# A change to a kernel

A Trainium2 kernel in raw Bass. Each change is traced through the code before it is run; then its result is given, and at the end why.

## The inputs

From the reference program:

~~~python
D_MODEL = 1024
BATCH = 1
SEQ = 512
DEPTH = 2
N_META = 16
BLOCK_Q = 128
MIX_WIDTH = D_MODEL // 2
V_HEAD_DIM = 64
MLA_HEADS = MIX_WIDTH // V_HEAD_DIM
QK_NOPE_DIM = 64
QK_ROPE_DIM = 32
QK_HEAD_DIM = QK_NOPE_DIM + QK_ROPE_DIM
Q_LORA_RANK = 3 * D_MODEL // 8
KV_LORA_RANK = D_MODEL // 4
ROPE_BASE = 10000.0
CONV_WIDTH = MIX_WIDTH
CONV_K = 3
S5_WIDTH = MIX_WIDTH
S5_GROUP = 16
S5_GROUPS = S5_WIDTH // S5_GROUP
S5_STATE = 64
N_BRANCH = 3
D_FF = 128 * ((8 * D_MODEL // 3 + 127) // 128)
ALPHA = (2.0 * DEPTH) ** 0.25
BETA = (8.0 * DEPTH) ** -0.25
LN_EPS = 1e-5
RMS_EPS = 1e-6
IN_SPLITS = (Q_LORA_RANK, KV_LORA_RANK, QK_ROPE_DIM, CONV_WIDTH, CONV_WIDTH, CONV_WIDTH, S5_WIDTH, N_BRANCH * D_MODEL)
D_IN = sum(IN_SPLITS)
kernel_name = "hybrid_mla_shortconv_s5_deepnorm_macaron"
~~~

The reference program's inputs, by name, type and shape:

~~~text
x: float32 [1, 512, 1024]
meta: float32 [16, 1024]
ffn1_w_gate: float32 [2, 1024, 2816]
ffn1_w_up: float32 [2, 1024, 2816]
ffn1_w_down: float32 [2, 2816, 1024]
ln1_g: float32 [2, 1024]
ln1_b: float32 [2, 1024]
w_in: float32 [2, 1024, 5792]
mla_q_norm_g: float32 [2, 384]
mla_w_uq: float32 [2, 384, 768]
mla_kv_norm_g: float32 [2, 256]
mla_w_ukv: float32 [2, 256, 1024]
mla_w_o: float32 [2, 512, 1024]
conv_w: float32 [2, 3, 512]
conv_b: float32 [2, 512]
conv_w_out: float32 [2, 512, 1024]
s5_a_re: float32 [2, 32, 64]
s5_a_im: float32 [2, 32, 64]
s5_log_dt: float32 [2, 32]
s5_b_re: float32 [2, 32, 64, 16]
s5_b_im: float32 [2, 32, 64, 16]
s5_c_re: float32 [2, 32, 16, 64]
s5_c_im: float32 [2, 32, 16, 64]
s5_d: float32 [2, 32, 16]
s5_w_glu: float32 [2, 512, 512]
s5_b_glu: float32 [2, 512]
s5_w_out: float32 [2, 512, 1024]
w_o: float32 [2, 1024, 1024]
ln2_g: float32 [2, 1024]
ln2_b: float32 [2, 1024]
ffn2_w_gate: float32 [2, 1024, 2816]
ffn2_w_up: float32 [2, 1024, 2816]
ffn2_w_down: float32 [2, 2816, 1024]
ln3_g: float32 [2, 1024]
ln3_b: float32 [2, 1024]
~~~

## The kernel

This version passes the check below. Parts that the changes do not touch are left out, as marked.

~~~python
import numpy as np
import concourse.bass as bass
from concourse import mybir
from contextlib import ExitStack
P = 128
D_MODEL, SEQ, DEPTH, N_META = 1024, 512, 2, 16
L = SEQ + N_META
HALF = L // 2
TB = 3
SUM_AT = 272
MIX = D_MODEL // 2
HEADS, NOPE, ROPE, VDIM = 8, 64, 32, 64
# ... lines 13 to 19 left out
KD, NF, MT = D_MODEL // P, D_FF // P, MIX // P
TC = 8
NC = L // TC
# ... lines 23 to 76 left out
PC_GB, PC_D = 69, 73
PC_N = 77
# ... lines 79 to 84 left out
class Span:
    def __init__(self, first, blocks):
        self.half, self.blocks = (L - first) // 2, blocks
        self.tok = self.half // blocks
        self.all = slice(first, L)
        self.halves = [slice(first, first + self.half), slice(first + self.half, L)]
# ... lines 91 to 99 left out
    def done(self, ins):
        ins.then_inc(self.sem, 1)
        self.n += 1
        self.wait()
# ... lines 104 to 116 left out
def build(nc, t):
# ... lines 118 to 121 left out
    with ctx:
        UNIT = L * 4
        base = (nc.sbuf_base + 31) // 32 * 32
        ctx.enter_context(nc.sbuf_tensor("arena", [P, ARENA_WORDS], f32))
# ... lines 126 to 143 left out
        U = lambda k: m0 + k * UNIT
# ... lines 145 to 152 left out
        par, _ = new("par", [P, PC_N])
# ... lines 154 to 166 left out
        cl_at = end(TC * 2 * 512)
# ... lines 168 to 172 left out
        cl = at("s5_out", [P, TC, 2, 512], f32, cl_at)
        lfS = at("s5_in_states", [P, 2, PAIRS, GROUP, TC], f32, end(2 * PAIRS * GROUP * TC))
# ... lines 175 to 177 left out
        ug = at("s5_u", [P, TC, MT, NC], f32, U(0))
# ... lines 179 to 191 left out
        back = at("s5_back", [P, 4, HALF], f32, U(10))
        K = at("s5_toeplitz", [P, MT, TC, P], f32, lfT_at)
        yh = at("s5_y_hi", [P, MT, L], f32r, U(41))
        yl = at("s5_y_lo", [P, MT, L], f32r, U(45))
# ... lines 196 to 213 left out
        ghf, yhf, ohf, shf, mhf = (v.bitcast(f32) for v in (gh, yh, oh, sh, mh))
        kvh3, kvl3 = (v[:, 0:2 * L].rearrange("p (k t) -> p k t", k=2) for v in (kvh, kvl))
        ps = ctx.enter_context(nc.psum_tensor("ps", [P, 8, 512], f32))
        pair = lambda k, sp=EVERY: ps[:, 2 * k:2 * k + 2, 0:sp.half]
        two = lambda ap: ap.rearrange("p (h t) -> p h t", h=2)
        HALVES = [slice(0, HALF), slice(HALF, L)]
        def edge(b, j):
            bank, c0 = (1, EDGE_AT) if j == NQ - 1 else (2 + (NQ * b + j) % 2, j * P)
            return ps[0:EDGE, bank, c0:c0 + min(QT[j][1], 32)]
        def sem(name):
            return ctx.enter_context(nc.semaphore(name))
# ... lines 225 to 234 left out
        dve_step, passed = sem("dve_step"), sem("passed")
# ... lines 236 to 250 left out
        k_zero, k_ready, k_taken, y_ready, y_taken, gelu_done, yh_done, y_split = (
            sem("k_zero"), sem("k_ready"), sem("k_taken"), sem("y_ready"), sem("y_taken"), sem("gelu_done"),
            sem("yh_done"), sem("y_split"))
# ... lines 254 to 350 left out
        def _(pool):
# ... lines 352 to 364 left out
            def root(l, which, h):
                sp = norm_span(l * 3 + which)
                pool.wait_ge(ln_var, (l * 3 + which) * 2 + (h + 1))
                v = tok_root[0:sp.tok, h, 0:sp.blocks]
                pool.tensor_tensor(v, v, minus_half[0:sp.tok, :].to_broadcast([sp.tok, sp.blocks]),
# ... lines 370 to 401 left out
        def _(pe):
# ... lines 403 to 477 left out
            def layer_norm_sums(n, h):
                pe.wait_ge(ln_sums, n * 3 + (h + 3))
                sp = norm_span(n)
                for src, bank in ((stat[:, 1], 4 + h), (stat[:, 2], 6 + h)):
                    for j in range(sp.blocks):
                        t0 = sp.halves[h].start + j * sp.tok
                        ins = nc.tensor.matmul(ps[0:sp.tok, bank, SUM_AT + j:SUM_AT + j + 1], src[:, t0:t0 + sp.tok],
                                               ones[:, 0:1], start=True, stop=True)
                    ins.then_inc(ln_stat, 1)
            def spread(n, h, src, bank):
                sp = norm_span(n)
                for j in range(sp.blocks):
                    ins = nc.tensor.transpose(ps[:, bank, j * sp.tok:(j + 1) * sp.tok],
                                              src[0:sp.tok, h, j:j + 1].to_broadcast([sp.tok, P]), ident[0:sp.tok, 0:sp.tok])
# ... lines 492 to 499 left out
            def last_tiles(l, which, c, hi, lo, nk):
# ... lines 501 to 503 left out
                for h in range(2):
                    for d in range(WHOLE, KD):
# ... lines 506 to 512 left out
                        for p, (w, x) in enumerate(((w_hi, hi), (w_hi, lo), (w_lo, hi))):
# ... lines 514 to 517 left out
                            for k in range(nk):
                                ins = nc.tensor.matmul(ps[:, bank, 0:sp.half], w[:, s, k * P:(k + 1) * P],
# ... lines 520 to 576 left out
            def turn_inputs(l, n):
# ... lines 578 to 582 left out
                for k in range(4):
                    ins = nc.tensor.transpose(ps[:, 4 + n % 4, k * P:(k + 1) * P],
# ... lines 585 to 599 left out
            def s5_states_in(l):
                pe.wait_ge(u_stacked, l * 128 + 128)
                pe.wait_ge(lf_taken, l * 8 + 8)
                for m in range(MT):
                    pe.wait_ge(m1_taken, l * (N_M1 - 1) + (STATES_AT + m + 1))
                    for ri in range(2):
                        for q in range(4):
                            for g in range(2):
                                p = 4 * m + q
                                ins = nc.tensor.matmul(ps[64 * g:64 * g + 64, 2 * m + ri, q * NC:(q + 1) * NC],
# ... lines 610 to 634 left out
            def s5_toeplitz(l):
                pe.wait_ge(cl_ready, l + 1)
                for m in range(MT):
                    for q in range(4):
                        p = 4 * m + q
                        for ri in range(2):
                            ins = nc.tensor.matmul(ps[32 * q:32 * q + 32, 2 + m, 0:TC * 32],
# ... lines 642 to 645 left out
            def s5_outputs(l):
# ... lines 647 to 649 left out
                for m in range(MT):
                    a = 2 * (m % 2)
                    if m >= 2:
                        pe.wait_ge(y_taken, l * MT + (m - 1))
                    for j in range(TC):
                        for bank, (lo, up) in enumerate(((0, 4), (4, 8))):
# ... lines 656 to 658 left out
                            nc.tensor.matmul(ps[:, a + bank, (s0 - lo) * NC:4 * NC], K[:, m, j, :],
                                             ug[:, s0 - j:up - j, m, :], start=j == 0, stop=False,
                                             skip_group_check=True)
                    for s in range(TC):
                        for ri in range(2):
                            for q in range(4):
                                p = 4 * m + q
                                ins = nc.tensor.matmul(
                                    ps[32 * q:32 * q + 32, a + s // 4, (s % 4) * NC:(s % 4 + 1) * NC],
                                    cl[:, s, ri, p * 32:(p + 1) * 32], X[:, ri, p, :],
                                    start=False, stop=ri == 1, skip_group_check=True)
                    ins.then_inc(y_ready, 1)
            def glu(l):
                pe.wait_ge(conv_taken, l * 3 * MT + 3 * MT)
                by_tiles(l, [pair(k) for k in GLU_PAIR], B_GLU, yh, yl, y_split, l * MT, nk=MT,
                         free=[None, None, (y_taken, l * MT + MT - 1), (y_taken, l * MT + MT)])
            def values(l):
                pe.wait_ge(lat_ready, l * 5 + 5)
                for k in range(2):
# ... lines 678 to 680 left out
                    for i in range(NQ):
                        if k == 0 and i % 2 == 0:
                            pe.wait_ge(glu_sig, l * MT + (1, 2, 3)[i // 2])
                        tok = slice(k * L + i * P, k * L + (i + 1) * P)
                        for n, (x, w) in enumerate(((kvh, w_hi), (kvl, w_hi), (kvh, w_lo))):
                            ins = nc.tensor.matmul(ps[:, V_BANK[i], :], x[:, tok], w[:, s, 0:HEADS * VDIM],
# ... lines 687 to 693 left out
            def heads(l):
# ... lines 695 to 717 left out
                def scores(h0, b, j):
# ... lines 719 to 722 left out
                    if j < NQ - 1:
                        ins = nc.tensor.matmul(ps[0:nq, j % 2, 0:q0 + nq], qT[0:QKD, b, q0:q0 + nq],
                                               kT[0:QKD, b, 0:q0 + nq], start=True, stop=True)
                    else:
                        for h in range(2):
                            ins = nc.tensor.matmul(ps[0:nq, h, 0:HALF], qT[0:QKD, b, q0:q0 + nq],
                                                   kT[0:QKD, b, h * HALF:(h + 1) * HALF], start=True, stop=True)
                    ins.then_inc(s_done, 1)
                def transposes(h0, b, j):
# ... lines 732 to 735 left out
                    for k in range(j):
                        nc.tensor.transpose(ps[:, 2 + buf, k * P:(k + 1) * P], pr[:, buf, k * P:(k + 1) * P], ident[:])
# ... lines 738 to 747 left out
                def values_sum(h0, b, parts=(0, 1)):
                    for k in range(NQ):
                        k0, nk = KT[k]
                        for part in parts:
# ... lines 752 to 756 left out
                            ins = nc.tensor.matmul(
                                ps[64 * part:64 * part + 64, 4 + 2 * b + part, q0 - first:end - first],
# ... lines 759 to 842 left out
            for n in range(WARM):
                nc.tensor.matmul(ps[:, 7, 0:P], ones[:], ones[:], start=True, stop=True)
# ... lines 845 to 859 left out
        def _(act):
# ... lines 861 to 889 left out
            def norm_tile(l, which, k, h):
# ... lines 891 to 896 left out
                if h == 0:
                    ACTV(xh[:, k, sp.halves[0]], ps[:, 1 + 2 * (k % 2), 0:sp.half], ACT.Identity,
                         bias=par[:, col:col + 1]).then_inc(ln_hi, 1)
                    return
                ACTV(z[:, k, sp.halves[1]], z[:, k, sp.halves[1]], ACT.Identity, bias=par[:, col:col + 1]).then_inc(ln_out[1], 1)
# ... lines 902 to 905 left out
            def norm_out(l, which, k):
                col = PC_LN + which * 16 + 8 + k
                sp = norm_span(l * 3 + which)
                if which == 2:
# ... lines 910 to 913 left out
                    ACTV(z[:, k, sp.halves[0]], ps[:, 1 + 2 * (k % 2), 0:sp.half], ACT.Identity,
                         bias=par[:, col:col + 1]).then_inc(ln_out[0], 1)
# ... lines 916 to 977 left out
            def take_turned(l, n):
                act.wait_ge(lf_turned, l * 8 + (n + 1))
                ACTV(lfT[:, n % 2, 4 * (n // 2):4 * (n // 2) + 4],
                     ps[:, 4 + n % 4, :].rearrange("p (q n) -> p q n", q=4)).then_inc(lf_taken, 1)
            def take_toeplitz(l):
                wait_apart(act, k_zero, l + 1)
                for m in range(MT):
                    act.wait_ge(k_ready, l * MT + (m + 1))
                    for q in range(4):
                        r = slice(32 * q, 32 * q + 32)
                        ACTV(K[r, m, :, r], ps[r, 2 + m, 0:TC * 32].rearrange("p (j o) -> p j o", j=TC)).then_inc(k_taken, 1)
# ... lines 989 to 1007 left out
            for l in range(DEPTH):
# ... lines 1009 to 1011 left out
                act.dma_start(par[:], t["par"][ds(l, 1)].rearrange("a p c -> (a p) c")).then_inc(par_in, 16)
# ... lines 1013 to 1016 left out
                for n in range(N_M1):
                    c = B_M1 + n
                    if n == MT:
                        wait_apart(act, m1_taken, l * (N_M1 - 1) + (MT + 4))
                        for qg in range(8):
                            act.dma_start(u8[:, qg].rearrange("p m c -> p (m c)"),
                                          ug[GROUP * qg:GROUP * (qg + 1)].rearrange("h s m c -> h s (m c)")
# ... lines 1024 to 1032 left out
                    if n < MT:
                        for h in range(2):
                            out = ug[:, :, n, h * HC:(h + 1) * HC]
                            ins = ACTV(out, src[:, h].rearrange("p (c s) -> p s c", s=TC))
# ... lines 1037 to 1047 left out
                for m in range(MT):
                    act.wait_ge(y_taken, l * MT + (m + 1))
                    ACTV(ug[:, :, m], ug[:, :, m], ACT.Gelu_apprx_tanh).then_inc(gelu_done, 1)
# ... lines 1051 to 1054 left out
                for m in range(MT):
# ... lines 1056 to 1059 left out
                    ACTV(two(stat[:, m]), pair(GLU_PAIR[m]), ACT.Sigmoid,
                         bias=par[:, PC_GB + m:PC_GB + m + 1]).then_inc(glu_sig, 1)
                for k in range(2):
                    round_ahead(l, B_V + k)
                for k in range(NQ):
                    act.wait_ge(v_done, l * NQ + (k + 1))
                    ACTV(V[:, k], ps[:, V_BANK[k], :]).then_inc(v_taken, 1)
# ... lines 1067 to 1080 left out
                def exps(i, b, j):
# ... lines 1082 to 1086 left out
                    src, dst = (ps[0:nq, j % 2, 0:q0 + nq], pr[0:nq, buf, 0:q0 + nq]) if j < NQ - 1 else (
# ... lines 1088 to 1090 left out
                def copy_t(i, b, j):
# ... lines 1092 to 1094 left out
                    if j:
                        ACTV(PT[:, 0:j, q0:q0 + P], ps[:, bank, 0:j * P].rearrange("p (k q) -> p k q", q=P))
                    w = min(nq, 32)
                    ACTV(PT[0:EDGE, j, j * P:j * P + EDGE], edge(b, j)[:, w - EDGE:w]).then_inc(pt_done, 1)
                def take_o(i, b):
                    wait_apart(act, pv_done, 2 * (l * HEADS) + i * 4 + 2 * (b + 1))
                    for part in range(2):
                        first, end = PV_AT[part:part + 2]
                        ins = ACTV(olf[64 * b:64 * b + 64, ds(i, 1), first:end].rearrange("p a t -> p (a t)"),
                                   ps[64 * part:64 * part + 64, 4 + 2 * b + part, 0:end - first])
# ... lines 1105 to 1154 left out
        def _(dve):
            tt, ts, stt = nc.vector.tensor_tensor, nc.vector.tensor_scalar, nc.vector.scalar_tensor_tensor
            MUL, ADD, SUB = ALU.mult, ALU.add, ALU.subtract
# ... lines 1158 to 1160 left out
            def split_tile(st, hi, lo, rest, after=None):
                st.done(ts(hi, rest, 1.0, None, MUL))
                return tt(lo, rest, hi.bitcast(f32), SUB)
            def layer_norm(l, which, st, scale, bd):
# ... lines 1165 to 1167 left out
                def take(k):
                    dve.wait_ge(chunk_done, done_at(l, bd + k))
                    ins = stt(two(z[:, k, sp.all]), pair(k % 2, sp), scale, two(z[:, k, sp.all]), MUL, ADD)
                    follow(ins, z_taken, t0 + (k + 3))
                def add_tile(k):
                    st.done(tt(pair(2, sp), pair(2, sp), two(z[:, k, sp.all]), ADD))
                def add_square(k, square):
                    dve.wait_ge(ln_square, n * 12 + square)
                    st.done(tt(pair(3, sp), pair(3, sp), two(stat[:, 3 + k % 2, sp.all]), ADD))
                def take_half(k, h):
# ... lines 1178 to 1182 left out
                    ins = stt(z[:, k, cols], ps[:, HALF_BANK[h][k - WHOLE], 0:sp.half], scale, z[:, k, cols], MUL, ADD)
                    follow(ins, z_half[h], n * 4 + (k - 3) + 4 * h)
                    total = ps[:, 4 + h, 0:sp.half]
                    st.done(tt(total if k < KD - 1 else stat[:, 1, cols], total, z[:, k, cols], ADD))
                def add_half_square(k, h, square):
                    cols, total = sp.halves[h], ps[:, 6 + h, 0:sp.half]
                    dve.wait_ge(ln_square, n * 12 + square)
                    return tt(total if k < KD - 1 else stat[:, 2, cols], total, stat[:, 3 + k % 2, cols], ADD)
                if which == 1:
                    take(0)
                    take(1)
                dve.wait_ge(ln_stat, n * 5 + 3)
                st.done(ts(pair(3, sp), pair(2, sp), 1.0 / (2 * P), None, MUL))
                for k in range(KD):
                    ins = tt(two(z[:, k, sp.all]), two(z[:, k, sp.all]), pair(3, sp), SUB)
                follow(ins, ln_dev, n + 1)
                if which != 1:
                    take(0)
                st.done(ts(pair(2, sp), two(z[:, 0, sp.all]), 1.0, None, MUL))
                if which != 1:
                    take(1)
                add_tile(1)
                for k in (2, 3):
                    take(k)
# ... lines 1207 to 1215 left out
                def tail(h):
                    cols = sp.halves[h]
                    mean, root = ps[:, 4 + h, 0:sp.half], ps[:, 6 + h, 0:sp.half]
                    scaled = lambda k: z[:, k, cols] if h else ps[:, 1 + 2 * (k % 2), 0:sp.half]
                    sums, squares = (ps[0:sp.tok, b + h, SUM_AT:SUM_AT + sp.blocks] for b in (4, 6))
                    m_, v_, t_ = (v[0:sp.tok, h, 0:sp.blocks] for v in (tok_mean, tok_root, tok_tmp))
                    dve.wait_ge(ln_stat, n * 5 + (4 + 2 * h))
                    follow(ts(m_, sums, 1.0 / D_MODEL, None, MUL), ln_mean, n * 2 + (h + 1))
                    st.done(tt(t_, m_, m_, MUL))
                    dve.wait_ge(ln_stat, n * 5 + (5 + 2 * h))
                    st.done(stt(v_, squares, 1.0 / D_MODEL, t_, MUL, SUB))
                    ts(v_, v_, LN_EPS / ALPHA ** 2, None, ADD).then_inc(ln_var, 1)
                    dve.wait_ge(ln_wide, n * 4 + (2 * h + 3))
                    dev = lambda k: tt(z[:, k, cols], z[:, k, cols], mean, SUB)
# ... lines 1230 to 1237 left out
                    for k in range(KD + 1):
                        if k < KD:
# ... lines 1240 to 1245 left out
                            stt(scaled(k), z[:, k, cols], par[:, col:col + 1], root, MUL, MUL).then_inc(ln_scaled, 1)
                        if k + 3 < KD:
                            st.done(dev(k + 3))
                        if k and h == 0 and n < 3 * DEPTH - 1:
                            dve.wait_ge(ln_hi, m * KD + k)
                            col = PC_LN + which * 16 + k - 1
                            stt(xl[:, k - 1, cols], scaled(k - 1), par[:, col + 8:col + 9],
                                xhf[:, k - 1, cols], ADD, SUB).then_inc(x_ready[h], 1)
# ... lines 1254 to 1260 left out
            def layer_norm_shift(sp):
                tt(about[:, sp.all], z[:, 0, sp.all], z[:, 1, sp.all], ADD).then_inc(ln_sums, 1)
            def ffn(l, b0, w, st):
                sp = stream(l) if w else EVERY
                for part, ((f0, nf), at_) in enumerate(zip(PARTS, PART_AT)):
                    bu, bd = b0 + at_, b0 + at_ + 2 * nf
                    t0 = takes_at(l, 2 * w, part)
                    for f in range(nf):
# ... lines 1269 to 1273 left out
                        st.done(ts(gh[:, f, sp.all], glf[:, f, sp.all], 1.0, None, MUL))
                        tt(gl[:, f, sp.all], glf[:, f, sp.all], ghf[:, f, sp.all], SUB).then_inc(hid_done, 1)
                        if w == 0:
                            tables_beside(l, part, f, st)
                        if w == 1 and part == 0:
                            for k in ((f,), (f, f + 2))[f >= 4]:
                                cols = sp.halves[0]
                                tt(z[:, k, cols], xhf[:, k, cols], xlf[:, k, cols], ADD)
# ... lines 1282 to 1285 left out
                    for d in range(KD):
                        dve.wait_ge(chunk_done, done_at(l, bd + d))
                        ins = stt(two(z[:, d, sp.all]), pair(d % 2, sp), 0.5 / ALPHA, two(z[:, d, sp.all]), MUL, ADD)
# ... lines 1289 to 1311 left out
            def s5_angles(l, st):
# ... lines 1313 to 1316 left out
                st.done(ts(q(5), q(4), TWO_PI_INV, ROUND, MUL, ADD))
                st.done(ts(q(5), q(5), ROUND, None, SUB))
                for c in (PI_A, PI_B, PI_C):
                    st.done(stt(q(4), q(5), -c, q(4), MUL, ADD))
                ts(q(4), q(4), SIN_MAX, -SIN_MAX, ALU.min, ALU.max).then_inc(trig_in, 1)
            def s5_turn(l, st):
# ... lines 1323 to 1325 left out
                st.done(ts(q(7), q(7), -2.0, 1.0, MUL, ADD))
# ... lines 1327 to 1329 left out
                for k in range(3):
# ... lines 1331 to 1335 left out
                    tt(re, q(8), q(9), SUB)
                    st.done(ts(im, q(10), 2.0, None, MUL))
                    mag = up
            def s5_coefficients(l, st):
# ... lines 1340 to 1342 left out
                st.done(tt(q(8), q(8), q(9), ADD))
                st.done(ts(q(8), q(8), -0.5, 1.5, MUL, ADD))
# ... lines 1345 to 1348 left out
                st.done(tt(q(5), q(5), q(8), ADD))
                nc.vector.reciprocal(q(5), q(5))
                st.done(ts(q(8), s5lam[:, 0], -1.0, None, ADD))
# ... lines 1352 to 1355 left out
                tt(q(3), q(3), q(4), ADD)
                st.done(tt(q(6), q(6), q(7), SUB))
                tt(s5cf[:, 0], q(3), q(5), MUL)
                tt(s5cf[:, 1], q(6), q(5), MUL)
                st.done(ts(q(11), q(8), 1.0, None, MUL))
                dve.wait_ge(b_in, l * 32 + 32)
            def cmul(st, out, ar, ai, br, bi, n):
# ... lines 1363 to 1369 left out
                tt(out[0], f(p4[0]), f(p4[1]), SUB)
                st.done(tt(out[1], f(p4[2]), f(p4[3]), ADD))
# ... lines 1372 to 1374 left out
            def in_step(l, j, st):
# ... lines 1376 to 1379 left out
                br, bi = own if j == 0 else [lfS[:, n, :, :, TC - j] for n in range(2)]
                cmul(st, [lfS[:, n, :, :, TC - 1 - j] for n in range(2)], each(s5lam[:, 0], GROUP),
                     each(s5lam[:, 1], GROUP), br, bi, GROUP)
                if j == TC - 1:
                    dve.sem_inc(lf_ready, 1)
            def turn_step(l, d, st):
                wr, wi = turns
                if d == 0:
                    dve.memset(wr[:, :, 0:1], 1.0)
                    dve.memset(wi[:, :, 0:1], 0.0)
                    for n in range(2):
                        ins = ts(turns[n][:, :, 1], turn[:, n], 1.0, None, MUL)
# ... lines 1392 to 1398 left out
            def out_step(l, j, st):
                if j == 1:
                    dve.wait_ge(c_in, l * 16 + 16)
                    st.done(ts(cl[:, 0, 1], cl[:, 0, 1], -1.0, None, MUL))
# ... lines 1403 to 1410 left out
                tt(cl[:, j, 0], p4[0], p4[1], ADD)
                st.done(tt(cl[:, j, 1], p4[2], p4[3], SUB))
                if j == TC - 1:
                    dve.sem_inc(cl_ready, 1)
            def conv_tile(l, m, st):
# ... lines 1416 to 1421 left out
                taken(ts(two(stat[:, 0]), there(0), 1.0, None, MUL), 0)
                taken(tt(two(conv_u[:, 2:]), two(stat[:, 0]), there(1), MUL), 1)
                tap = lambda j: par[:, PC_CW + 4 * j + m:PC_CW + 4 * j + m + 1]
                st.done(ts(stat[:, 0], conv_u[:, 2:], tap(2), par[:, PC_CB + m:PC_CB + m + 1], MUL, ADD))
                for j in (1, 0):
                    st.done(stt(stat[:, 0], conv_u[:, j:j + L], tap(j), stat[:, 0], MUL, ADD))
                taken(tt(two(zlf[:, m]), two(stat[:, 0]), there(2), MUL), 2)
                split_tile(st, zh[:, m], zl[:, m], zlf[:, m]).then_inc(conv_done, 1)
            def scan_begin(l, st):
                dve.wait_ge(x_ready[1], l * 24 + 16)
                dve.memset(decays[:, :, 0:1], 0.0)
                ts(decays[:, :, 1:NC], decay[:].unsqueeze(2).to_broadcast([P, PAIRS, NC - 1]), 1.0, None, MUL)
                st.done(dve.memset(X[:, :, :, 0:1].rearrange("p r q c -> p (r q) c"), 0.0))
                N = NC - 1
                t2 = [stat[:, n, 0:4 * N].rearrange("p (q c) -> p q c", q=4) for n in range(2)]
                for m in range(MT):
                    dve.wait_ge(f_ready, l * MT + (m + 1))
                    fr, fi = (ps[:, 2 * m + n, 0:4 * NC].rearrange("p (q c) -> p q c", q=4)[:, :, 0:N] for n in range(2))
                    wr, wi = (v[:, 4 * m:4 * m + 4, 1:NC] for v in turns)
                    gr, gi = (X[:, n, 4 * m:4 * m + 4, 1:NC] for n in range(2))
                    tt(gr, fr, wr, MUL)
                    tt(t2[0], fi, wi, MUL)
                    tt(gi, fi, wr, MUL)
                    follow(tt(t2[1], fr, wi, MUL), f_taken, l * MT + (m + 1))
                    tt(gr, gr, t2[0], ADD)
                    ins = tt(gi, gi, t2[1], SUB)
                    st.done(ins)
            def scan(l, st):
                for n in range(2):
                    y = X[:, n].rearrange("p q c -> p (q c)")
                    ins = nc.vector.tensor_tensor_scan(y, decays[:].rearrange("p q c -> p (q c)"), y, 0.0, MUL, ADD)
                st.done(ins)
            def scan_turned_back(l, m, st):
                a, b, c, d = (back[:, n] for n in range(4))
                wr, wi = (v[:, 4 * m:4 * m + 4].rearrange("p q c -> p (q c)") for v in turns)
                yr, yi = (X[:, n, 4 * m:4 * m + 4].rearrange("p q c -> p (q c)") for n in range(2))
                tt(a, yr, wr, MUL)
                tt(b, yi, wi, MUL)
                tt(c, yr, wi, MUL)
                st.done(tt(d, yi, wr, MUL))
                tt(yr, a, b, SUB)
                ins = tt(yi, c, d, ADD)
                if m < MT - 1:
                    st.done(ins)
                else:
                    follow(ins, scan_done, l + 1)
                    dve.memset(K[:], 0.0).then_inc(k_zero, 1)
            def latent_sums(l, st):
                for n, (src, k1, m0_) in enumerate(((cqf, 3, MT), (kvf, 2, MT + 3))):
                    for k in range(k1):
                        dve.wait_ge(m1_taken, l * (N_M1 - 1) + (m0_ + k + 5))
                        dst = stat[:, 3 + n] if k == 0 else stat[:, 0]
                        ins = tt(dst, src[:, k], src[:, k], MUL)
                        if k:
                            st.done(ins)
                            ins = tt(stat[:, 3 + n], stat[:, 3 + n], stat[:, 0], ADD)
                        if k < k1 - 1:
                            st.done(ins)
                    ins.then_inc(rms_sums, 1)
                dve.wait_ge(chunk_done, done_at(l, B_M1 + N_M1 - 1))
                src = pair((N_M1 - 1) % 4)
                tt(two(kr[64:96]), src[64:96], two(rope_cos[64:96]), MUL)
                follow(tt(two(stat[64:96, 2]), src[96:128], two(rope_sin[96:128]), MUL), kr_taken, l + 1)
                tt(kr[64:96], kr[64:96], stat[64:96, 2], ADD).then_inc(kr_done, 1)
            def latent_stats(l):
                dve.wait_ge(rms_stat, l * 2 + 2)
                for n, width in enumerate((QR, KVR)):
                    ins = ts(two(stat[:, 3 + n]), pair(2 + n), 1.0 / width, RMS_EPS, MUL, ADD)
                ins.then_inc(rms_taken, 1)
            def latents_begin(l, st):
                for v in (kvh, kvl):
                    dve.memset(v[:, 2 * L:2 * L + P].bitcast(f32), 0.0)
                dve.wait_ge(rms_sd, l + 1)
                for n in range(2):
                    ins = nc.vector.reciprocal(stat[:, 3 + n], stat[:, 3 + n])
                st.done(ins)
            def latent_tiles(l, n, st):
                src, hi, lo, k1, col = ((cqf, cqh, cql, 3, PC_QG), (kvf, kvh3, kvl3, 2, PC_KG))[n]
                for k in range(k1):
                    g = par[:, col + k:col + k + 1]
                    st.done(tt(src[:, k], src[:, k], stat[:, 3 + n], MUL))
# ... lines 1503 to 1520 stand in the diff
                    tt(tok(slf[:, m]), gelu, tok(stat[:, m]), MUL).then_inc(glu_out, 1)
            def heads(l, st):
                scale = QKD ** -0.5
                at_head = lambda i, b: l * HEADS + i * 2 + b
                def rope_q(i, b):
                    dve.wait_ge(chunk_done, done_at(l, B_HEAD + 4 * b) + i * 8)
                    src = pair(3 - b)
                    tt(two(qT[64:96, b]), src[64:96], two(rope_cos[64:96]), MUL)
                    follow(tt(two(stat[64:96, 1 + b]), src[96:128], two(rope_sin[96:128]), MUL),
                           q_turned, at_head(i, b) + 1)
                    tt(qT[64:96, b], qT[64:96, b], stat[64:96, 1 + b], ADD).then_inc(q_ready, 1)
                def row_max(i, b, j):
                    q0, nq = QT[j]
                    col = NQ * b + j
                    dve.wait_ge(s_done, at_head(i, b) * NQ + (j + 1))
                    if j < NQ - 1:
                        diag, row, ax = ps[0:nq, j % 2, q0:q0 + nq], ps[0:nq, j % 2, 0:q0 + nq], AX.X
                    else:
                        diag, row, ax = ps[:, 1, q0 - HALF:L - HALF], pair(0), AX.XY
                    st.done(tt(diag, diag, mask[0:nq, 0:nq], ADD))
                    st.done(nc.vector.tensor_reduce(small[0:nq, 0, col:col + 1], row, ax, ALU.max))
                    ts(small[0:nq, 1, col:col + 1], small[0:nq, 0, col:col + 1], -scale, None,
                       MUL).then_inc(nb_ready, 1)
                def normalise(i, b, j):
                    q0, nq = QT[j]
                    col, buf = NQ * b + j, (NQ * b + j) % 2
                    dve.wait_ge(p_exp, at_head(i, b) * NQ + (j + 1))
                    st.done(nc.vector.reciprocal(small[0:nq, 3, col:col + 1], small[0:nq, 2, col:col + 1]))
                    n = q0 + nq
                    ts(pr[0:nq, buf, 0:n], pr[0:nq, buf, 0:n], small[0:nq, 3, col:col + 1], None,
                       MUL).then_inc(p_ready, 1)
                def take_branch(i, b):
                    dve.wait_ge(conv_sig, at_head(i, b) + 1)
                    dve.wait_ge(chunk_done, done_at(l, B_HEAD + 4 * b + 3) + i * 8)
                    sp = stream(l)
                    dst = mlf[:, ds(i * 2 + b, 1), sp.all].rearrange("p a (h t) -> p (a h) t", h=2)
                    stt(dst, two(stat[:, 0, sp.all]), 1.0, pair(3 - b, sp), ADD, MUL).then_inc(conv_mul, 1)
                def head(i, b, i_next, last=False):
                    row_max(i, b, 0)
                    row_max(i, b, 1)
                    normalise(i, b, 0)
                    normalise(i, b, 1)
                    row_max(i, b, 2)
                    row_max(i, b, 3)
                    normalise(i, b, 2)
                    normalise(i, b, 3)
                    row_max(i, b, 4)
                    take_branch(i, b)
                    normalise(i, b, 4)
                    if not last:
                        rope_q(i_next, 1 - b)
                dve.wait_ge(glu_out, l * MT + MT)
                for k in range(NQ - 1):
                    dve.memset(PT[:, k, k * P:k * P + EDGE], 0.0)
                rope_q(0, 0)
                with loop(dve, 0, HEADS // 2 - 1) as i:
                    st.enter(i, 30)
                    head(i, 0, i)
                    head(i, 1, i + 1)
                    st.leave(HEADS // 2 - 1)
                head(HEADS // 2 - 1, 0, HEADS // 2 - 1)
                head(HEADS // 2 - 1, 1, 0, last=True)
            def split_branches(l, st):
                for m in range(MT):
                    st.done(ts(sh[:, m], slf[:, m], 1.0, None, MUL))
                    tt(sl[:, m], slf[:, m], shf[:, m], SUB).then_inc(s_split, 1)
                dve.wait_ge(o_done, l * HEADS + HEADS)
                for m in range(MT):
                    st.done(ts(oh[:, m], olf[:, m], 1.0, None, MUL))
                    tt(ol[:, m], olf[:, m], ohf[:, m], SUB).then_inc(o_split, 1)
            def merge(l, st):
                sp = stream(l)
                with loop(dve, 0, KD // 2) as i:
                    st.enter(i, 6)
                    for b in range(2):
                        k = ds(i * 2 + b, 1)
                        flat = lambda ap: ap[:, k, sp.all].rearrange("p a t -> p (a t)")
                        for r in range(2):
                            n = 2 * b + r
                            dve.wait_ge(gate_sig, l * 2 * KD + i * 4 + (n + 3))
                            dve.wait_ge(chunk_done, done_at(l, B_MERGE + 2 * n + 1) + i * 8)
                            ins = stt(two(stat[:, 2, sp.all]), two(stat[:, n % 2, sp.all]), 1.0,
                                      pair(2 * (n % 2) + 1, sp), ADD, MUL)
                            follow(ins, merge_mul, l * 2 * KD + i * 4 + (n + 3))
                            st.done(tt(flat(mlf), flat(mlf), stat[:, 2, sp.all], ADD))
                        tt(flat(z), flat(xhf), flat(xlf), ADD)
                        st.done(ts(flat(mh), flat(mlf), 1.0, None, MUL))
                        tt(flat(ml), flat(mlf), flat(mhf), SUB).then_inc(mix_done, 1)
# ... lines 1609 to 1617 left out
            ts(ones_hi[:], ones[:], 1.0, None, MUL).then_inc(ones_set, 1)
            dve.wait_ge(table_set, 1)
            for h in range(2):
                for k in range(KD):
# ... lines 1622 to 1625 left out
                    ts(xh[:, k, HALVES[h]], z[:, k, HALVES[h]], 1.0, None, MUL).then_inc(first_hi, 1)
                    dve.wait_ge(first_hi, h * KD + k + 1)
                    tt(xl[:, k, HALVES[h]], z[:, k, HALVES[h]], xhf[:, k, HALVES[h]], SUB).then_inc(x_ready[h], 1)
# ... lines 1629 to 1659 left out
def _layout(inp):
# ... lines 1661 to 1669 left out
    a["par"] = np.ascontiguousarray(np.concatenate(cols, 2))
# ... lines 1671 to 1706 left out
~~~

## The check

Each version is built for the chip and then run in the instruction-level simulator with its race detector on. The run must end, and the outputs must be finite and agree with the reference within bounds. A version can fail by a data race, a semaphore race, a deadlock, NaN or inf, wrong values, a read of memory that it has not written, or a refusal by the build. The simulator fills memory that was never written with NaN and refuses most reads of bytes that still belong to an earlier tile. The race detector takes semaphore waits and drains, with what follows from them, as order. Queue order serves between TensorE's matmuls and transposes, except in the row-tile case below; on another engine it does not order a compute instruction's write after an earlier compute instruction's read, whatever the distance. It also counts as data races, when nothing orders them, two engines on one PSUM bank and 32-partition quadrant, reads included; two matmuls from different row tiles of one tiling mode into one bank and quadrant; and two Pool instructions in which different Q7 cores both read or both write the same 16 partitions, the cores being counted from each operand's start partition. A wait on an engine's compute instruction covers its earlier compute instructions. Most reads of SBUF or PSUM bytes last written under another tensor's name are refused, padding included.

## Change 1, to the kernel above

~~~diff
--- before.py
+++ after.py
@@ -1503,18 +1503,25 @@
                     st.done(ts(hi[:, k], src[:, k], g, None, MUL))
                     stt(lo[:, k], src[:, k], g, hi[:, k].bitcast(f32), MUL, SUB).then_inc(lat_ready, 1)
             def s5_outputs(l, st):
-                for m in range(MT):
-                    dve.wait_ge(y_ready, l * MT + (m + 1))
-                    half = lambda ap: ap.rearrange("p (h s) c -> p h s c", h=2)
+                half = lambda ap: ap.rearrange("p (h s) c -> p h s c", h=2)
+                tok = lambda ap: ap.rearrange("p (c s) -> p c s", s=TC)
+                def take(m):
                     stt(half(ug[:, :, m]), half(ug[:, :, m]), par[:, PC_D + m:PC_D + m + 1],
                         ps[:, 2 * (m % 2):2 * (m % 2) + 2, 0:HALF].rearrange("p h (s c) -> p h s c", s=TC // 2),
                         MUL, ADD).then_inc(y_taken, 1)
-                tok = lambda ap: ap.rearrange("p (c s) -> p c s", s=TC)
-                for m in range(MT):
+                def split_gelu(m):
                     dve.wait_ge(gelu_done, l * MT + (m + 1))
                     gelu = ug[:, :, m].rearrange("p s c -> p c s")
                     st.done(ts(tok(yh[:, m]), gelu, 1.0, None, MUL))
                     tt(tok(yl[:, m]), gelu, tok(yhf[:, m]), SUB).then_inc(y_split, 1)
+                for m in range(MT - 1):
+                    dve.wait_ge(y_ready, l * MT + (m + 1))
+                    take(m)
+                dve.wait_ge(y_ready, l * MT + MT)
+                split_gelu(0)
+                take(MT - 1)
+                for m in range(1, MT):
+                    split_gelu(m)
                 for m in range(MT):
                     dve.wait_ge(glu_sig, l * MT + (m + 1))
                     gelu = ug[:, :, m].rearrange("p s c -> p c s")
~~~

### Trace

1. The diff has one hunk, inside the VectorE function `s5_outputs(l, st)`.
 - `half` and `tok` move to the top. They are pure views.
 - `take(m)` is the old first loop's body without its wait: it reads and writes `ug[:, :, m]`, reads `par` and PSUM banks 2*(m%2) and 2*(m%2)+1, and increments `y_taken`.
 - `split_gelu(m)` is the old second loop's body: it waits `gelu_done`, reads `ug[:, :, m]`, writes `yh[:, m]` and `yl[:, m]`, and increments `y_split`.
 - The new order is take 0, 1, 2; wait `y_ready` at l*4+4; split 0; take 3; split 1, 2, 3. The `glu_sig` loop after it is untouched.

2. Values for l=0. VectorE waits `y_ready` 1, then take(0) gives `y_taken` 1. It waits 2, then take(1) gives 2. It waits 3, then take(2) gives 3. It waits 4, then split_gelu(0) waits `gelu_done` 1 and gives `y_split` 1. take(3) gives `y_taken` 4. Splits 1, 2, 3 wait `gelu_done` 2, 3, 4 and give `y_split` 2, 3, 4. For l=1 the same happens with 4 added: `y_ready` 5 to 8, `y_taken` 5 to 8. The totals per layer are 4 and 4, as before, and each semaphore still has one incrementing engine. `take(m)` has no wait of its own, but each call is preceded by one at m+1 or more, take(3) by l*4+4. The counts agree.

3. Can the new wait for `gelu_done` ahead of take(3) close a cycle? ScalarE runs `act.wait_ge(y_taken, l * MT + (m + 1))` and then the gelu of m. Gelu 0 needs `y_taken` 1, which take(0) has already issued. ScalarE then blocks at gelu 3 for `y_taken` 4; by then `gelu_done` is 3, so VectorE's wait for 1 is met. TensorE at m=2 waits `y_taken` 1 and at m=3 waits `y_taken` 2. Both come from takes issued before VectorE waits `y_ready` 4, so `y_ready` 4 arrives. No ring forms in the printed lines. ScalarE's lines just before the gelu loop are left out, but take(0), take(1) and take(2) are issued exactly as before.

4. Can `glu` on TensorE block the chain? It is called with `y_split` from l*MT, and its fourth tile is guarded by `(y_taken, l * MT + MT)`. take(3) waits only for `y_ready` 4, whose increment belongs to `s5_outputs` on TensorE, and split_gelu(0) waits only for ScalarE. Neither waits for a glu matmul, so TensorE may sit on `y_split` 2 while VectorE goes on.

5. Does split_gelu(0) now write `yh` at U(41) and `yl` at U(45) over something still in use? Tables such as `K`, `cl` and `X` have placements partly left out, so an overlap cannot be excluded by address. The old order reached this write after `y_ready` 4 and `gelu_done` 1. The new order has `dve.wait_ge(y_ready, l * MT + MT)` directly before `split_gelu(0)`, and the call itself waits `gelu_done` 1. `ins.then_inc(y_ready, 1)` sits on the last matmul of m=3, and matmuls complete in program order, so every read of `K`, `cl`, `X` and `ug` by `s5_outputs` is over. The foreign waits ahead of the first `yh` write are the same set as before.

6. What of VectorE's own earlier reads, which queue order does not cover on this engine? Everything up to take(0) is covered: `y_taken` 1 is met by take(0), ScalarE waits on it, and VectorE waits on that gelu. Reads by take(1) and take(2) have no such cover, but they touch `ug`, `par` and PSUM. `ug` spans TC*MT*NC = 8*4*66 = 2112 words, which is 4 units, U(0) to U(4), against U(41) onwards. `par` comes from `new` and holds live parameters for the whole layer. Neither is under `yh` or `yl`.

7. take(3) now follows split_gelu(0) on the same queue. It writes `ug[:, :, 3]`, while the split read `ug[:, :, 0]`. In `[P, TC, MT, NC]` these are word ranges s*264+198 to s*264+263 and s*264 to s*264+65, which are disjoint. Gelus 1 and 2 on ScalarE may run beside take(3) on slices 1 and 2, also disjoint. Within the split, `st.done(ts(...))` orders the `yh` write before the subtraction reads `yhf`, and `gelu_done` 1 orders ScalarE's in-place write before both reads. For splits 1 to 3, `gelu_done` m+1 does the same.

8. The real new overlap is in PSUM. `y_split` 1 now fires before take(3), so TensorE may start glu tile 0 while VectorE reads banks 2 and 3. The PSUM page of the Trainium skill makes two engines on one bank and quadrant a collision, whatever the columns. Which pair does tile 0 use? `GLU_PAIR` is defined in a line left out. The guards are `free=[None, None, (y_taken, l * MT + MT - 1), (y_taken, l * MT + MT)]`. A count of 3 frees banks 0 and 1 after take(2), and a count of 4 frees banks 2 and 3 after take(3). That fits tiles three and four being pairs 0 and 1, leaving pairs 2 and 3, banks 4 to 7, for the first two. Tile 0 would then be apart from banks 2 and 3.

9. Are banks 4 to 7 free that early? Earlier VectorE readers of those banks, such as the scan's takes and `latent_stats`, are printed as functions whose call sites are left out. If issued before take(0), they are covered by TensorE's own wait on `y_taken` 1. `conv_taken` is waited at the head of `glu`. Those facts do not depend on take(3). Finishing tile 0 needs all four slices of `yh`, hence `y_split` 4, which is issued after take(3).

10. Does the early `y_split` let TensorE read unfinished data? It is incremented by the `yl` subtraction of slice m, after the `yh` write has been waited for. The inner waits of `by_tiles` are left out; its arguments show the base l*MT and a per-slice count. Slice order 0 to 3 is unchanged, so a count of k still means slices below k.

11. Operands: `take` has one PSUM input and one SBUF tensor input, as before; shapes are unchanged. `tok` and `half` are defined ahead of every use, the `glu_sig` loop included. The number of `st.done` calls is unchanged, so the step counter stays consistent.

12. Weighing: no deadlock, wrong count or new overlap in SBUF was found. The riskiest new access is take(3)'s read of banks 2 and 3 beside glu tile 0. It is closed by the `free` list, which ties those banks to `(y_taken, l * MT + MT)` on the fourth tile; the unseen `GLU_PAIR` leaves some doubt. The `yh` and `yl` writes are closed by the wait on `y_ready` l*MT+MT placed before split_gelu(0). The forecast is that this version passes.

Verdict before the run: it passes the check (chance of passing: 88 in 100).

### Result

The version passed the check. It also gave the right result on a Trainium2 chip.

## Why change 1 passed

A near version failed with a data race:

~~~text
RaceCondition: Single-core race (core 0)
READ(s5_out_79) without proper synchronization with prior op WRITE(s5_y_hi_100) which is DVE instruction #531, but this READ is only synchronized with DVE instructions through #529.
Prior Instruction I-21649 : DVE TensorScalarPtr wait:S[gelu_done]>=1 out=[dt.float32r@s5_y_hi_100_set:[[2112, 128], [1, 528]]] in=[dt.float32@s5_u_85_set:[[2112, 128], [1, 66], [264, 8]], 1] op0=AluOpType.mult reverse0=False op1=AluOpType.bypass reverse1=False apply_transpose=False is_tensor_scalar_addr=False is_scalar_tensor_tensor=False is_tensor_tensor_scan=False negate_second_output=False  update:S[dve_step]++1
[cut]
~~~

From that version to this one:

~~~diff
--- before.py
+++ after.py
@@ -1506,15 +1506,21 @@
                 half = lambda ap: ap.rearrange("p (h s) c -> p h s c", h=2)
                 tok = lambda ap: ap.rearrange("p (c s) -> p c s", s=TC)
-                for m in range(MT + 1):
-                    if m < MT:
-                        dve.wait_ge(y_ready, l * MT + (m + 1))
-                        stt(half(ug[:, :, m]), half(ug[:, :, m]), par[:, PC_D + m:PC_D + m + 1],
-                            ps[:, 2 * (m % 2):2 * (m % 2) + 2, 0:HALF].rearrange("p h (s c) -> p h s c", s=TC // 2),
-                            MUL, ADD).then_inc(y_taken, 1)
-                    if m:
-                        dve.wait_ge(gelu_done, l * MT + m)
-                        gelu = ug[:, :, m - 1].rearrange("p s c -> p c s")
-                        st.done(ts(tok(yh[:, m - 1]), gelu, 1.0, None, MUL))
-                        tt(tok(yl[:, m - 1]), gelu, tok(yhf[:, m - 1]), SUB).then_inc(y_split, 1)
+                def take(m):
+                    stt(half(ug[:, :, m]), half(ug[:, :, m]), par[:, PC_D + m:PC_D + m + 1],
+                        ps[:, 2 * (m % 2):2 * (m % 2) + 2, 0:HALF].rearrange("p h (s c) -> p h s c", s=TC // 2),
+                        MUL, ADD).then_inc(y_taken, 1)
+                def split_gelu(m):
+                    dve.wait_ge(gelu_done, l * MT + (m + 1))
+                    gelu = ug[:, :, m].rearrange("p s c -> p c s")
+                    st.done(ts(tok(yh[:, m]), gelu, 1.0, None, MUL))
+                    tt(tok(yl[:, m]), gelu, tok(yhf[:, m]), SUB).then_inc(y_split, 1)
+                for m in range(MT - 1):
+                    dve.wait_ge(y_ready, l * MT + (m + 1))
+                    take(m)
+                dve.wait_ge(y_ready, l * MT + MT)
+                split_gelu(0)
+                take(MT - 1)
+                for m in range(1, MT):
+                    split_gelu(m)
                 for m in range(MT):
                     dve.wait_ge(glu_sig, l * MT + (m + 1))
~~~

`yh` ("s5_y_hi") and `cl` ("s5_out") share arena bytes; the printed lines give U(41) and `cl_at` without showing this, but the message pairs the two names. So `split_gelu(0)` may write `yh[:, 0]` only after TensorE's last `cl` read in `s5_outputs`. `dve.wait_ge(y_ready, l * MT + MT)` before `split_gelu(0)` ensures that: `ins.then_inc(y_ready, 1)` sits on the last matmul of each m, and the PSUM and TensorE pages say matmuls complete in program order.

The near version waited only for `l * MT + (m + 1)`. In its trip m=1 it had `y_ready` 2, ran take 1, waited `gelu_done` 1 and wrote `yh[:, 0]`, with TensorE's m=2 and m=3 groups possibly still reading `cl`. The message shows that write: DVE #531, `wait:S[gelu_done]>=1`, output s5_y_hi_100. The reader is cut off; it is likely a TensorE matmul of m=2, whose wait `y_taken` 1 points to take 0, likely #529.

Moving take 3 behind the split is harmless: it touches another `ug` slice, and gelu 0 needs only `y_taken` 1. The deciding rule shows in the message: between two engines, a wait must order a write and a read of shared bytes.

The trace in hindsight. Step 5 decided it: it left the overlap of `yh` with `cl` open and closed it by `y_ready` l*MT+MT before the first split. The message confirms that this overlap is real. Step 3's chain recounts correctly: takes 0 to 2 give `y_taken` 3, enough for gelu 0 and for TensorE's m=3, which needs 2. The 2112 words, 4 units and the ranges in step 7 also recount. One sentence of step 6 is false, without effect on the verdict: take(1) is covered. TensorE's m=3 waits `y_taken` 2, which take(1) meets, and VectorE waits `y_ready` 4 from that m=3 before `split_gelu(0)`. Only take(2) has no such cover, and the address argument of step 6 serves for it.

Steps 8 and 9 rested on the unprinted `GLU_PAIR` and call sites, step 10 on the unprinted inside of `by_tiles`. The pass settles the bank doubt for the simulator's check; the chip run shows a right result there, not the absence of every possible overlap.

To carry over. When a write is moved earlier among pipelined groups, check that its wait covers the last matmul reading any table that may share its bytes, not just the group that produced its own data.
